# A change to a kernel

A Trainium2 kernel in Tile for eight cores. Each change is traced through the code before it is run; then its result is given, and at the end why.

## The inputs

From the reference program:

~~~python
D_MODEL = 1024
BATCH = 1
SEQ = 1024
DEPTH = 1
ATT_HEADS = 8
ATT_KV_HEADS = 2
ATT_HEAD_DIM = 64
ATT_WIDTH = ATT_HEADS * ATT_HEAD_DIM
WINDOW = 128
ATT_BLOCK = 128
N_BUCKETS = 32
MAX_DISTANCE = 128
ML_HEADS = 4
ML_DQK = 64
ML_DV = 128
ML_WIDTH = ML_HEADS * ML_DV
ML_CHUNK = 64
CONV_K = 4
D_MIX = ATT_WIDTH + ML_WIDTH
IN_SPLITS = [ATT_WIDTH, ATT_KV_HEADS * ATT_HEAD_DIM, ATT_KV_HEADS * ATT_HEAD_DIM,
             ML_HEADS * ML_DQK, ML_HEADS * ML_DQK, ML_WIDTH, ML_WIDTH, ML_HEADS, ML_HEADS]
N_IN = sum(IN_SPLITS)
SPLIT_POINTS = [int(v) for v in np.cumsum(IN_SPLITS)[:-1]]
N_GROUPS = 4
EXPERTS_PER_GROUP = 4
N_EXPERTS = N_GROUPS * EXPERTS_PER_GROUP
TOP_K = 2
D_FF_EXPERT = 512
EPS = 1e-6
kernel_name = "hymba_swa_mlstm_hier_moe"
_drawn_inputs = setup_float32
def setup_float32(seed: int = 0) -> dict:
    key = jax.random.key(0)
    ks = jax.random.split(key, 20)
    f32 = jnp.float32
    nrm = lambda k, shape, s: jax.random.normal(k, shape, f32) * s
    gate_b = jnp.concatenate([
        nrm(ks[9], (DEPTH, ML_HEADS), 0.1),
        jnp.linspace(3.0, 6.0, ML_HEADS, dtype=f32)[None, :] + nrm(ks[10], (DEPTH, ML_HEADS), 0.1)], axis=-1)
    return {
        "x": nrm(ks[0], (BATCH, SEQ, D_MODEL), 1.0),
        "rel_bias": nrm(ks[1], (N_BUCKETS, ATT_HEADS), 0.5),
        "norm_mix_g": 1.0 + nrm(ks[2], (DEPTH, D_MODEL), 0.02),
        "w_in": nrm(ks[3], (DEPTH, D_MODEL, N_IN), D_MODEL ** -0.5),
        "q_norm_g": 1.0 + nrm(ks[4], (DEPTH, ATT_HEAD_DIM), 0.02),
        "k_norm_g": 1.0 + nrm(ks[5], (DEPTH, ATT_HEAD_DIM), 0.02),
        "attn_sink": nrm(ks[6], (DEPTH, ATT_HEADS), 0.5),
        "conv_w": nrm(ks[7], (DEPTH, CONV_K, 2 * ML_HEADS * ML_DQK), CONV_K ** -0.5),
        "conv_b": nrm(ks[8], (DEPTH, 2 * ML_HEADS * ML_DQK), 0.02),
        "gate_b": gate_b,
        "mlstm_norm_g": 1.0 + nrm(ks[11], (DEPTH, ML_WIDTH), 0.02),
        "w_out": nrm(ks[12], (DEPTH, D_MIX, D_MODEL), D_MIX ** -0.5),
        "norm_ffn_g": 1.0 + nrm(ks[13], (DEPTH, D_MODEL), 0.02),
        "w_router_group": nrm(ks[14], (DEPTH, D_MODEL, N_GROUPS), D_MODEL ** -0.5),
        "b_router_group": nrm(ks[15], (DEPTH, N_GROUPS), 0.01),
        "w_router_expert": nrm(ks[16], (DEPTH, D_MODEL, N_EXPERTS), D_MODEL ** -0.5),
        "b_router_expert": nrm(ks[17], (DEPTH, N_EXPERTS), 0.01),
        "w_gate": nrm(ks[18], (DEPTH, N_EXPERTS, D_MODEL, D_FF_EXPERT), D_MODEL ** -0.5),
        "w_up": nrm(jax.random.fold_in(ks[18], 1), (DEPTH, N_EXPERTS, D_MODEL, D_FF_EXPERT), D_MODEL ** -0.5),
        "w_down": nrm(ks[19], (DEPTH, N_EXPERTS, D_FF_EXPERT, D_MODEL), D_FF_EXPERT ** -0.5),
    }
def setup_float32(seed=0):
    import zlib
    import numpy as np
    out = dict(_drawn_inputs(seed))
    spreads = {}
    factors = {'q_norm_g': 6.43,
     'k_norm_g': 6.996,
     'attn_sink': 64.0,
     'conv_b': 2.866,
     'mlstm_norm_g': 10.103,
     'b_router_group': 62.3,
     'b_router_expert': 14.593,
     'norm_ffn_g': 3.235}
    for name, (base, spread) in spreads.items():
        noise = np.random.default_rng([zlib.crc32(name.encode()), seed]).standard_normal(out[name].shape)
        drawn = base * np.exp(spread * noise) if base else spread * noise
        out[name] = __import__('jax').numpy.asarray(drawn.astype(out[name].dtype))
    for name, factor in factors.items():
        out[name] = (out[name] * factor).astype(out[name].dtype)
    return out
def setup_inputs():
    return {k: jnp.asarray(v).astype(jnp.bfloat16) for k, v in setup_float32(0).items()}
~~~

## The kernel

This version passes the check below. Parts that the changes do not touch are left out, as marked.

~~~python
# ... lines 1 to 5 stand in the diff
ACT = mybir.ActivationFunctionType
ALU = mybir.AluOpType
AX = mybir.AxisListType
BF = mybir.dt.bfloat16
F32 = mybir.dt.float32
I32 = mybir.dt.int32
U32 = mybir.dt.uint32
GROUPS = [list(range(8))]
NEG = -1.0e30
EPS = 1e-6
CAP = 256
def input_shard_spec():
# ... lines 18 to 52 stand in the diff
    oh = np.zeros((32, 384), np.float32)
    for i in range(384):
        d = int(dist[i])
        if 0 <= d < 128:
            if d < 16:
                b = d
            else:
                b = 16 + int(np.float32(np.log(np.float32(d) / np.float32(16)) / math.log(8.0)) * np.float32(16))
                b = min(b, 31)
            oh[b, i] = 1.0
    msk = np.where((dist >= 0) & (dist < 128), 0.0, NEG).astype(np.float32)
    return oh, np.broadcast_to(msk[None], (8, 384)).astype(np.float32)
def kernel(tc, ins, outs):
# ... lines 66 to 76 stand in the diff
        pc[c, :, 8] = 1.0 if c > 0 else 0.0
        pc[c, :, 9] = 0.0 if c > 0 else NEG
    pctab = nc.inline_tensor(pc, name="pctab")
    gr_d = nc.dram_tensor("gr_d", [8, 384], BF)
    t_all = nc.dram_tensor("t_all", [1024, 1024], BF)
    zbuf = nc.dram_tensor("zbuf", [1152, 1024], BF)
    with (
        tc.sbuf_pool(name="cst", bufs=1) as cp,
        tc.sbuf_pool(name="wts", bufs=1) as wp,
        tc.sbuf_pool(name="per", bufs=1) as gp,
        tc.psum_pool(name="psb", bufs=1) as pb,
    ):
# ... lines 89 to 117 stand in the diff
        ldw(0, 512)
        ldw(1792, 2304)
        gb_i = cp.tile([4, 1], BF, name="gb_i")
# ... lines 121 to 130 stand in the diff
        P.dma_start(out=mg[:], in_=ins["mlstm_norm_g"][0:1, :].to_broadcast([128, 512]))
        fg = cp.tile([128, 1024], BF, name="fg")
        P.dma_start(out=fg[:], in_=ins["norm_ffn_g"][0:1, :].to_broadcast([128, 1024]))
        rbias = cp.tile([128, 20], BF, name="rbias")
        P.dma_start(out=rbias[:, 0:4], in_=ins["b_router_group"][0:1, :].to_broadcast([128, 4]))
        P.dma_start(out=rbias[:, 4:20], in_=ins["b_router_expert"][0:1, :].to_broadcast([128, 16]))
# ... lines 137 to 170 stand in the diff
            psn[0] += 1
            return pb.tile(shape, dt, name=f"ps{psn[0]}", tag=tag, bufs=bufs)
        pp_ = ps([128, 32], BF, tag="a")
        T.transpose(pp_[:], prm[:], idb[0:32, 0:32])
        par = cp.tile([128, 32], F32, name="par")
# ... lines 176 to 219 stand in the diff
            n = 0
            for k in range(8):
                for h in (hi, lo):
                    T.matmul(pst, lhsT=W[:, k, c0:c0 + m], rhs=h[:, k, toks], start=(n == 0), stop=(n == 15))
                    n += 1
        def projR(pst, c0, w, b):
            n = 0
            for k in range(8):
                for h in (hi, lo):
# ... lines 229 to 237 stand in the diff
        ip = sp.tile([4, 128], F32, name="ip")
        fp = sp.tile([4, 128], F32, name="fp")
        V.tensor_tensor(ip[:], pgi[:], rbc[0:4, own], op=ALU.mult)
        V.tensor_tensor(fp[:], pgf[:], rbc[0:4, own], op=ALU.mult)
        V.tensor_scalar(ip[:], ip[:], gb_i[:], None, op0=ALU.add)
        V.tensor_scalar(fp[:], fp[:], gb_f[:], None, op0=ALU.add)
        af = sp.tile([4, 128], F32, name="af")
        V.scalar_tensor_tensor(af[:], fp[:], -1.0, fp[:], op0=ALU.mult, op1=ALU.max)
        A.activation(af[:], af[:], ACT.Exp, scale=-1.0)
        A.activation(af[:], af[:], ACT.Ln, bias=1.0)
        lf = sp.tile([4, 128], F32, name="lf")
# ... lines 249 to 257 stand in the diff
        pgt = ps([128, 128], tag="a")
        T.transpose(pgt[:], gt[:], idf)
        gT = sp.tile([128, 128], F32, name="gT")
        V.tensor_copy(gT[:], pgt[:])
        mloc = sp.tile([128, 4], F32, name="mloc")
# ... lines 263 to 273 stand in the diff
            A.activation(DT[:, sl], pd[:, sl], ACT.Exp, bias=gT[:, h:h + 1])
        qk = sp.tile([128, 4, 131], F32, name="qk")
        cv = sp.tile([128, 4, 128], F32, name="cv")
        en = sp.tile([128, 4, 128], F32, name="en")
# ... lines 278 to 284 stand in the diff
                m = mm * 2 + m2
                V.tensor_tensor(qk[:, m, :], pq[:, m2, :], rbc[:, halo], op=ALU.mult)
# ... lines 287 to 304 stand in the diff
        A.activation(vm[:, :, 0:128], pv[:].rearrange("p (h v) -> p h v", h=4), ACT.Copy, scale=rx[:, 1:2])
        kw = sp.tile([128, 4, 64], F32, name="kw")
        pk = ps([128, 2, 128], tag="a")
        for i in range(2):
            T.transpose(pk[:, i, :], qkT[:, 2 + i, :], idf)
        for h in range(4):
            V.tensor_scalar(kw[:, h, :], pk[:, h // 2, (h % 2) * 64:(h % 2) * 64 + 64], wsx[:, h:h + 1], None, op0=ALU.mult)
        ux = sp.tile([128, 2, 132], F32, name="ux")
        V.memset(ux[:, :, 131:132], 0.0)
        agr = sp.tile([4, 2], F32, name="agr")
        V.tensor_copy(agr[:, 0:1], cm[:, 127:128])
        V.tensor_copy(agr[:, 1:2], Fl[:, 127:128])
        for i in range(2):
            pu = ps([128, 132], tag="a")
            for h2 in range(2):
# ... lines 320 to 333 stand in the diff
            i, q0 = h // 2, (h % 2) * 64
            dst = pst if q0 == 0 else pst2
# ... lines 336 to 342 stand in the diff
            for h2 in range(2):
                h = 2 * i + h2
                T.matmul(pi_[:, h2, :], lhsT=SD[:, h, :], rhs=vm[:, h, :], start=True, stop=True)
            A.activation(ini[:, 2 * i:2 * i + 2, :], pi_[:], ACT.Copy)
        qkr = sp.tile([128, 12, 64], F32, name="qkr")
# ... lines 348 to 359 stand in the diff
        V.tensor_tensor(sq[:], qkr[:], qkr[:], op=ALU.mult)
        ssq = sp.tile([128, 12], F32, name="ssq")
        V.reduce_sum(ssq[:], sq[:], axis=AX.X)
        rsqrt(ssq[:], ssq[:], 1.0 / 64)
        V.tensor_tensor(qkr[:], qkr[:], ssq[:].unsqueeze(2).to_broadcast([128, 12, 64]), op=ALU.mult)
# ... lines 365 to 374 stand in the diff
            T.transpose(ptk[:, b * 128:b * 128 + 128], qkr[:, 8 + 2 * b:10 + 2 * b, :].rearrange("p h d -> p (h d)"), idf)
        A.activation(kT[:], ptk[:], ACT.Copy)
# ... lines 377 to 383 stand in the diff
                T.matmul(psc[bk][:, h2, :], lhsT=qT[q0:q0 + 64, j, :], rhs=kT[q0:q0 + 64, :], start=False, stop=(h2 == 1))
            V.reduce_max(mx[:, 2 * bk:2 * bk + 2], psc[bk][:], axis=AX.X)
# ... lines 386 to 389 left out
        V.tensor_tensor(es[:], sink[:], mx[:], op=ALU.subtract)
        A.activation(es[:], es[:], ACT.Exp)
        sm = sp.tile([128, 8], F32, name="sm")
        Pm = sp.tile([128, 8, 256], BF, name="Pm")
        for h in range(8):
            A.activation(Pm[:, h, :], psc[h // 2][:, h % 2, :], ACT.Exp, bias=nm[:, h:h + 1], accum_out=sm[:, h:h + 1])
        V.tensor_tensor(sm[:], sm[:], es[:], op=ALU.add)
        V.reciprocal(sm[:], sm[:])
        mix = gp.tile([128, 1024], F32, name="mix")
        PT = sp.tile([128, 16, 128], BF, name="PT")
        for h4 in range(4):
# ... lines 401 to 407 stand in the diff
            kv = (h // 4) * 64
            n = 0
            for b in range(2):
                for vv in (vhi, vlo):
# ... lines 412 to 432 stand in the diff
        nmsk = sp.tile([128, 8], F32, name="nmsk")
        V.tensor_scalar(nmsk[:], pcs[:, 0:8], -1.0, -NEG, op0=ALU.add, op1=ALU.mult)
        V.tensor_tensor(val[:], gm[:], pf[:], op=ALU.subtract)
        V.tensor_tensor(val[:], val[:], tot[:].unsqueeze(2).to_broadcast([128, 2, 8]), op=ALU.add)
        V.tensor_tensor(val[:], val[:], ua[:, :, :, 129], op=ALU.add)
        V.tensor_tensor(val[:], val[:], nmsk[:].unsqueeze(1).to_broadcast([128, 2, 8]), op=ALU.add)
        mi = sp.tile([128, 2], F32, name="mi")
        V.reduce_max(mi[:], val[:], axis=AX.X)
        V.tensor_tensor(mi[:], mi[:], tot[:], op=ALU.max)
        V.tensor_tensor(val[:], val[:], mi[:].unsqueeze(2).to_broadcast([128, 2, 8]), op=ALU.subtract)
        A.activation(val[:], val[:], ACT.Exp)
        ci = sp.tile([128, 2, 129], F32, name="ci")
        for i in range(2):
            V.tensor_scalar(ci[:, i, :], ua[:, i, 0, 0:129], val[:, i, 0:1], None, op0=ALU.mult)
# ... lines 447 to 454 stand in the diff
        V.tensor_tensor(mr[:], mfl[:], mloc[:], op=ALU.max)
        ex = sp.tile([128, 12], F32, name="ex")
        V.tensor_tensor(ex[:, 0:4], mfl[:], mr[:], op=ALU.subtract)
        V.tensor_tensor(ex[:, 4:8], mloc[:], mr[:], op=ALU.subtract)
        V.tensor_scalar(ex[:, 8:12], mr[:], -1.0, None, op0=ALU.mult)
        A.activation(ex[:], ex[:], ACT.Exp)
        nu = sp.tile([128, 4, 129], F32, name="nu")
        for h in range(4):
            i, q0 = h // 2, (h % 2) * 64
            pin = ps([128, 129], tag="a")
            T.matmul(pin[:], lhsT=qkT[q0:q0 + 64, i, :], rhs=ci[q0:q0 + 64, i, :], start=True, stop=True)
            A.activation(nu[:, h, :], pin[:], ACT.Copy, scale=ex[:, h:h + 1])
            V.scalar_tensor_tensor(nu[:, h, :], ini[:, h, :], ex[:, 4 + h:5 + h], nu[:, h, :], op0=ALU.mult, op1=ALU.add)
# ... lines 468 to 477 left out
        for h in range(4):
            V.scalar_tensor_tensor(mix[:, 512 + h * 128:640 + h * 128], nu[:, h, 0:128], ssh[:, h:h + 1], og[:, h * 128:h * 128 + 128], op0=ALU.mult, op1=ALU.mult)
        stk.close()
        stk = ExitStack()
        sp = stk.enter_context(tc.sbuf_pool(name="ph2", bufs=1, reuse_waits="tile"))
        kp = stk.enter_context(tc.sbuf_pool(name="wrk", bufs=2, reuse_waits="tile"))
        def split_T(src, name):
# ... lines 485 to 488 left out
            for half in range(2):
                sl = slice(half * 512, half * 512 + 512)
                A.activation(h_[:, sl], src[:, sl], ACT.Copy)
                V.tensor_tensor(l_[:, sl], src[:, sl], h_[:, sl], op=ALU.subtract)
                for a, aT in ((h_, hT), (l_, lT)):
# ... lines 494 to 500 stand in the diff
                        V.tensor_copy(aT[:, half * 4:half * 4 + 4, :], pt[:])
            return h_, hT, lT
# ... lines 503 to 514 stand in the diff
        rsqrt(ss2[:], ss2[:], 1.0 / 1024)
        tt = sp.tile([128, 1024], F32, name="tt")
        V.scalar_tensor_tensor(tt[:], x1[:], ss2[:], fg[:], op0=ALU.mult, op1=ALU.mult)
        th, thT, tlT = split_T(tt, "t_")
        plg = ps([128, 20], tag="a")
        n = 0
        for k in range(8):
            for m_ in (thT, tlT):
                T.matmul(plg[:], lhsT=m_[:, k, :], rhs=wr[:, k, :], start=(n == 0), stop=(n == 15))
                n += 1
        lg = sp.tile([128, 20], F32, name="lg")
        V.tensor_tensor(lg[:], plg[:], rbias[:], op=ALU.add)
# ... lines 527 to 543 left out
        V.tensor_tensor(dl[:], top[:, 1:2], top[:, 0:1], op=ALU.subtract)
        A.activation(dl[:], dl[:], ACT.Exp)
        V.scalar_tensor_tensor(w12[:, 0:1], dl[:], 1.0, gs[:], op0=ALU.add, op1=ALU.mult)
        V.reciprocal(w12[:, 0:1], w12[:, 0:1])
# ... lines 548 to 550 left out
        V.tensor_scalar(comb[:], emf, top[:, 0:1], w12[:, 0:1], op0=ALU.is_equal, op1=ALU.mult)
        V.tensor_scalar(c2[:], emf, top[:, 1:2], w12[:, 1:2], op0=ALU.is_equal, op1=ALU.mult)
        V.tensor_tensor(comb[:], comb[:], c2[:], op=ALU.add)
        call = sp.tile([128, 8, 16], F32, name="call")
        with tc.collective(replica_groups=GROUPS, shared_outs=[t_all[:, :], call[:]], sems=2) as cc:
            r0, r1 = cc.sems
            i0 = cc.remote_dma_broadcast_einops(t_all[:, :], th[:], remote_sem=r0, repeat="R p f -> S (R p) f")
# ... lines 558 to 578 stand in the diff
        V.reduce_max(cmx[:], cnt[:], axis=AX.X)
        cmi = sp.tile([128, 1], I32, name="cmi")
        V.tensor_copy(cmi[:], cmx[:])
        pos = sp.tile([128, 16], F32, name="pos")
# ... lines 583 to 589 stand in the diff
        V.tensor_scalar(tl[:], tl[:], -1.0, -128.0, op0=ALU.add, op1=ALU.mult)
        V.tensor_tensor(pm[:], pos[:], tl[:], op=ALU.add)
        thj = sp.tile([128, 16, 8], F32, name="thj")
# ... lines 593 to 607 stand in the diff
        for e in range(2):
            psl = ps([128, 24], tag="a")
# ... lines 610 to 616 stand in the diff
            V.tensor_copy(gidx[:, e, :], psl[:, 0:8])
            V.tensor_copy(wsl[:, e, :], psl[:, 8:16])
        def expert(e, j0):
            tg = kp.tile([128, 2, 1024], BF, name="tg")
            tT = kp.tile([128, 8, 256], BF, name="tT")
            for jj in range(2):
                P.indirect_dma_start(out=tg[:, jj, :], out_offset=None, in_=t_all[:, :], in_offset=bass.IndirectOffsetOnAxis(ap=gidx[:, e, j0 + jj:j0 + jj + 1].bitcast(U32), axis=0))
                for kk in range(2):
# ... lines 625 to 631 stand in the diff
                    else:
                        V.tensor_copy(dst, pt[:])
            hh = kp.tile([128, 4, 256], BF, name="hh")
            for f in range(4):
                pg = ps([128, 512], tag="s", bufs=4)
                for q, w in ((0, WG[e]), (1, WU[e])):
                    for k in range(8):
                        T.matmul(pg[:, q * 256:q * 256 + 256], lhsT=w[:, k, f * 128:f * 128 + 128], rhs=tT[:, k, :], start=(k == 0), stop=(k == 7))
                sg = kp.tile([128, 256], F32, name="sg")
                A.activation(sg[:], pg[:, 0:256], ACT.Silu)
                V.tensor_tensor(hh[:, f, :], sg[:], pg[:, 256:512], op=ALU.mult)
            for jj in range(2):
                yt = kp.tile([128, 1024], BF, name="yt")
                for nh in range(2):
# ... lines 646 to 662 left out
        yall = W[:, :, 0:1024]
        with tc.collective(replica_groups=GROUPS, shared_outs=[yall], sems=1) as cc:
            (rs,) = cc.sems
            inc = cc.remote_dma_broadcast_einops(yall, zbuf[0:1024, :], remote_sem=rs, rearrange="R (S t) d -> S t R d")
            cc.wait_inc(rs, inc, acquire=[yall])
        fin = sp.tile([128, 1024], BF, name="fin")
        for nh in range(2):
# ... lines 670 to 676 stand in the diff
            (rs,) = cc.sems
            inc = cc.remote_dma_broadcast_einops(fall, fin[:], remote_sem=rs, repeat="R p f -> S p R f")
            cc.wait_inc(rs, inc, acquire=[fall])
        S.dma_start(out=out[0].rearrange("(r p) d -> p r d", p=128), in_=fall)
        stk.close()
~~~

## The check

Each version is built for the chip and then run in the instruction-level simulator with its race detector on. The run must end, and the outputs must be finite and agree with the reference within bounds. A version can fail by a data race, a semaphore race, a deadlock, NaN or inf, wrong values, a read of memory that it has not written, or a refusal by the build. The simulator fills memory that was never written with NaN and refuses most reads of bytes that still belong to an earlier tile. Tile gives a tile its slot at its first write; tiles of one tag take their slots in the order in which the code first writes them, while other ready work may be reordered; a deadlock over slots is found when the kernel is built.

## Change 1, to the kernel above

~~~diff
--- before.py
+++ after.py
@@ -1,5 +1,6 @@
 import math
 from contextlib import ExitStack
+import ml_dtypes
 import numpy as np
 import concourse.bass as bass
 from concourse import mybir
@@ -18,35 +19,15 @@
     ex = (None, ("core_a", "core_b", "hbm"), None, None)
     return {"w_gate": ex, "w_up": ex, "w_down": ex}
 def _consts():
-    c = {}
     p = np.arange(128)
-    c["ident"] = np.eye(128)
-    c["flip"] = np.eye(128)[::-1]
-    c["ones"] = np.ones((128, 128))
-    c["tri"] = (p[:, None] < p[None, :]).astype(np.float64)
-    c["iota"] = np.broadcast_to(p[None, :], (128, 128))
-    c["tokid"] = p[:, None] + 128 * np.arange(8)[None, :]
-    c["j128"] = np.broadcast_to(128.0 * np.arange(8)[None, :], (128, 8))
-    c["pad"] = (1024 + p)[:, None]
-    sel = np.zeros((128, 4, 128))
+    big = np.concatenate([np.eye(128), np.eye(128)[::-1], (p[:, None] < p[None, :]).astype(np.float64)], 1)
+    small = np.zeros((4, 768), np.float32)
     for h in range(4):
-        sel[h, h, :] = -1.0
-    c["nsel"] = sel.reshape(128, 512)
-    selp = np.zeros((128, 2, 128))
+        small[h, h * 128:h * 128 + 128] = -1.0
     for i in range(2):
-        selp[2 * i, i, :64] = 1.0
-        selp[2 * i + 1, i, 64:] = 1.0
-    c["selp"] = selp.reshape(128, 256)
-    e = np.zeros((128, 2, 128))
-    e[0, 0, :] = 1.0
-    e[64, 1, :] = 1.0
-    c["e064"] = e.reshape(128, 256)
-    off, cols, arrs = {}, 0, []
-    for k, v in c.items():
-        off[k] = (cols, v.shape[1])
-        cols += v.shape[1]
-        arrs.append(np.asarray(v, np.float32))
-    return np.concatenate(arrs, 1), off
+        small[2 * i, 512 + i * 128:512 + i * 128 + 64] = 1.0
+        small[2 * i + 1, 512 + i * 128 + 64:512 + i * 128 + 128] = 1.0
+    return big.astype(ml_dtypes.bfloat16), small
 def _bucket_onehot():
     n = np.arange(384)
     dist = 255 - n
@@ -66,11 +47,11 @@
     nc = tc.nc
     out = outs[0]
     V, A, P, S, T = nc.vector, nc.scalar, nc.gpsimd, nc.sync, nc.tensor
-    carr, coff = _consts()
-    NCC = carr.shape[1]
-    ctab = nc.inline_tensor(carr, name="ctab")
+    cbig, csmall = _consts()
+    ctab = nc.inline_tensor(cbig, name="ctab")
+    stab = nc.inline_tensor(csmall, name="stab")
     oh, mskrow = _bucket_onehot()
-    ohtab = nc.inline_tensor(np.concatenate([oh, np.concatenate([mskrow, np.zeros((24, 384), np.float32)], 0)], 1), name="ohtab")
+    ohtab = nc.inline_tensor(np.concatenate([oh, np.concatenate([mskrow, np.zeros((24, 384), np.float32)], 0)], 1).astype(ml_dtypes.bfloat16), name="ohtab")
     pc = np.zeros((8, 128, 12), np.float32)
     for c in range(8):
         pc[c, :, :8] = (np.arange(8) < c).astype(np.float32)[None]
@@ -89,29 +70,31 @@
         stk = ExitStack()
         sp = stk.enter_context(tc.sbuf_pool(name="ph1", bufs=1))
         pid = S.partition_id()
+        W = wp.tile([128, 8, 2312], BF, name="W")
+        win = ins["w_in"][0].rearrange("(k p) n -> p k n", p=128)
+        def ldw(a, b):
+            return S.dma_start(out=W[:, :, a:b], in_=win[:, :, a:b])
         xr = gp.tile([128, 2, 1024], BF, name="xr")
         S.dma_start(out=xr[:, 1, :], in_=ins["x"][0, bass.ds(pid * 128, 128), :])
+        cst = cp.tile([128, 384], BF, name="cst")
+        A.dma_start(out=cst[:], in_=ctab[:, :])
+        prm = cp.tile([32, 128], BF, name="prm")
+        V.memset(prm[:], 0.0)
+        A.dma_start(out=prm[0:8, :], in_=ins["norm_mix_g"][0, :].rearrange("(k p) -> k p", p=128))
+        P.dma_start(out=prm[8:24, :], in_=ins["conv_w"][0].rearrange("j (m p) -> (j m) p", p=128))
+        P.dma_start(out=prm[24:28, :], in_=ins["conv_b"][0, :].rearrange("(m p) -> m p", p=128))
+        for c in range(2):
+            P.dma_start(out=prm[28:29, c * 64:c * 64 + 64], in_=ins["q_norm_g"][:, :])
+            P.dma_start(out=prm[29:30, c * 64:c * 64 + 64], in_=ins["k_norm_g"][:, :])
+        rb = cp.tile([32, 8], BF, name="rb")
+        A.dma_start(out=rb[:], in_=ins["rel_bias"][:, :])
+        ohs = cp.tile([32, 768], BF, name="ohs")
+        A.dma_start(out=ohs[:], in_=ohtab[:, :])
+        ldw(2304, 2312)
+        ldw(768, 1024)
         S.dma_start(out=xr[:, 0, :], in_=ins["x"][0, bass.ds(((pid + 7) % 8) * 128, 128), :])
         pcs = cp.tile([128, 12], F32, name="pcs")
         S.dma_start(out=pcs[:], in_=pctab[bass.ds(pid, 1), :, :].rearrange("o p f -> (o p) f"))
-        cst = cp.tile([128, NCC], F32, name="cst")
-        A.dma_start(out=cst[:], in_=ctab[:, :])
-        C = lambda n: cst[:, coff[n][0]:coff[n][0] + coff[n][1]]
-        prm = cp.tile([32, 128], BF, name="prm")
-        V.memset(prm[:], 0.0)
-        A.dma_start(out=prm[0:8, :], in_=ins["norm_mix_g"][0, :].rearrange("(k p) -> k p", p=128))
-        A.dma_start(out=prm[8:24, :], in_=ins["conv_w"][0].rearrange("j (m p) -> (j m) p", p=128))
-        A.dma_start(out=prm[24:28, :], in_=ins["conv_b"][0, :].rearrange("(m p) -> m p", p=128))
-        A.dma_start(out=prm[28:29, 0:64], in_=ins["q_norm_g"][:, :])
-        A.dma_start(out=prm[28:29, 64:128], in_=ins["q_norm_g"][:, :])
-        A.dma_start(out=prm[29:30, 0:64], in_=ins["k_norm_g"][:, :])
-        A.dma_start(out=prm[29:30, 64:128], in_=ins["k_norm_g"][:, :])
-        W = wp.tile([128, 8, 2312], BF, name="W")
-        win = ins["w_in"][0].rearrange("(k p) n -> p k n", p=128)
-        def ldw(a, b):
-            S.dma_start(out=W[:, :, a:b], in_=win[:, :, a:b])
-        ldw(2304, 2312)
-        ldw(768, 1024)
         ldw(1024, 1280)
         ldw(1280, 1792)
         ldw(512, 768)
@@ -121,10 +104,8 @@
         gb_f = cp.tile([4, 1], BF, name="gb_f")
         P.dma_start(out=gb_i[:], in_=ins["gate_b"][0, 0:4].rearrange("(h o) -> h o", o=1))
         P.dma_start(out=gb_f[:], in_=ins["gate_b"][0, 4:8].rearrange("(h o) -> h o", o=1))
-        rb = cp.tile([32, 8], BF, name="rb")
-        P.dma_start(out=rb[:], in_=ins["rel_bias"][:, :])
-        ohs = cp.tile([32, 768], F32, name="ohs")
-        P.dma_start(out=ohs[:], in_=ohtab[:, :])
+        sml = cp.tile([4, 768], F32, name="sml")
+        P.dma_start(out=sml[:], in_=stab[:, :])
         sink = cp.tile([128, 8], BF, name="sink")
         P.dma_start(out=sink[:], in_=ins["attn_sink"][0:1, :].to_broadcast([128, 8]))
         mg = cp.tile([128, 512], BF, name="mg")
@@ -137,34 +118,24 @@
         wr = cp.tile([128, 8, 20], BF, name="wr")
         P.dma_start(out=wr[:, :, 0:4], in_=ins["w_router_group"][0].rearrange("(k p) n -> p k n", p=128))
         P.dma_start(out=wr[:, :, 4:20], in_=ins["w_router_expert"][0].rearrange("(k p) n -> p k n", p=128))
-        WO = wp.tile([128, 8, 1024], BF, name="WO")
-        wo = ins["w_out"][0].rearrange("(k p) n -> p k n", p=128)
-        S.dma_start(out=WO[:, 4:8, :], in_=wo[:, 4:8, :])
-        S.dma_start(out=WO[:, 0:4, :], in_=wo[:, 0:4, :])
-        zt = cp.tile([128, 2048], BF, name="zt")
-        P.memset(zt[:], 0.0)
-        zv = zbuf[0:1024, :].rearrange("(a p two) d -> a p (two d)", p=128, two=2)
-        for i in range(4):
-            S.dma_start(out=zv[i], in_=zt[:])
-        WG, WU, WD = [], [], []
-        for e in range(2):
-            g = wp.tile([128, 8, 512], BF, name=f"wg{e}")
-            u = wp.tile([128, 8, 512], BF, name=f"wu{e}")
-            d = wp.tile([128, 4, 1024], BF, name=f"wd{e}")
-            S.dma_start(out=g[:], in_=ins["w_gate"][0, e].rearrange("(k p) n -> p k n", p=128))
-            S.dma_start(out=u[:], in_=ins["w_up"][0, e].rearrange("(k p) n -> p k n", p=128))
-            S.dma_start(out=d[:], in_=ins["w_down"][0, e].rearrange("(k p) n -> p k n", p=128))
-            WG.append(g), WU.append(u), WD.append(d)
-        idb = cp.tile([128, 128], BF, name="idb")
-        V.tensor_copy(idb[:], C("ident"))
-        idf = C("ident")
-        flip = cp.tile([128, 128], BF, name="flip")
-        V.tensor_copy(flip[:], C("flip"))
-        epst = cp.tile([128, 1], F32, name="epst")
-        V.memset(epst[:], EPS)
+        idb = cst[:, 0:128]
+        flip = cst[:, 128:256]
+        idft = cp.tile([128, 128], F32, name="idft")
+        V.tensor_copy(idft[:], idb)
+        idf = idft[:]
+        ones = cp.tile([128, 128], F32, name="ones")
+        V.memset(ones[:], 1.0)
+        onb = cp.tile([128, 128], BF, name="onb")
+        V.memset(onb[:], 1.0)
+        e064 = cp.tile([128, 256], F32, name="e064")
+        V.memset(e064[:], 0.0)
+        V.memset(e064[0:1, 0:128], 1.0)
+        V.memset(e064[64:65, 128:256], 1.0)
+        mh = cp.tile([128, 12], F32, name="mh")
+        V.memset(mh[:], -0.5)
         mskT = cp.tile([128, 128], BF, name="mskT")
         zero = cp.tile([128, 128], BF, name="zero")
-        P.memset(zero[:], 0.0)
+        V.memset(zero[:], 0.0)
         P.affine_select(out=mskT[:], in_=zero[:], pattern=[[1, 128]], compare_op=ALU.is_ge, fill=NEG, base=0, channel_multiplier=-1)
         psn = [0]
         def ps(shape, dt=F32, tag="a", bufs=2):
@@ -176,44 +147,45 @@
         V.tensor_copy(par[:], pp_[:])
         gg = cp.tile([128, 1], F32, name="gg")
         V.scalar_tensor_tensor(gg[:], par[:, 28:29], 0.125, par[:, 29:30], op0=ALU.mult, op1=ALU.mult)
-        ncb = cp.tile([128, 4], F32, name="ncb")
-        V.tensor_scalar(ncb[:], par[:, 24:28], -1.0, None, op0=ALU.mult)
-        ohb = cp.tile([32, 384], BF, name="ohb")
-        P.tensor_copy(ohb[:], ohs[:, 0:384])
         grp = ps([8, 384], tag="a")
-        T.matmul(grp[:], lhsT=rb[:], rhs=ohb[:], start=True, stop=True)
+        T.matmul(grp[:], lhsT=rb[:], rhs=ohs[:, 0:384], start=True, stop=True)
         grs = cp.tile([8, 384], BF, name="grs")
         V.tensor_tensor(grs[:], grp[:], ohs[0:8, 384:768], op=ALU.add)
-        P.dma_start(out=gr_d[:, :], in_=grs[:])
+        A.dma_start(out=gr_d[:, :], in_=grs[:])
         bias = cp.tile([128, 8, 256], BF, name="bias")
-        P.dma_start(out=bias[:], in_=bass.AP(tensor=gr_d, offset=0, ap=[[1, 128], [384, 8], [1, 256]]))
-        P.tensor_scalar(bias[:, :, 0:128], bias[:, :, 0:128], pcs[:, 9:10], None, op0=ALU.add)
+        S.dma_start(out=bias[:], in_=bass.AP(tensor=gr_d, offset=0, ap=[[1, 128], [384, 8], [1, 256]]))
+        V.tensor_scalar(bias[:, :, 0:128], bias[:, :, 0:128], pcs[:, 9:10], None, op0=ALU.add)
+        WO = wp.tile([128, 8, 1024], BF, name="WO")
+        wo = ins["w_out"][0].rearrange("(k p) n -> p k n", p=128)
+        S.dma_start(out=WO[:, 0:4, :], in_=wo[:, 0:4, :])
+        S.dma_start(out=WO[:, 4:8, :], in_=wo[:, 4:8, :])
         ssx = sp.tile([128, 2], F32, name="ssx")
         rx = sp.tile([128, 2], F32, name="rx")
         junk = gp.tile([128, 1024], F32, name="junk")
         for b in (1, 0):
             A.activation(junk[:], xr[:, b, :], ACT.Square, accum_out=ssx[:, b:b + 1])
         def rsqrt(dst, src, scale):
-            A.activation(dst, src, ACT.Ln, bias=epst[0:src.shape[0], :], scale=scale)
-            A.activation(dst, dst, ACT.Exp, scale=-0.5)
+            V.tensor_scalar(dst, src, scale, EPS, op0=ALU.mult, op1=ALU.add)
+            P.tensor_tensor(dst, dst, mh[:, 0:src.shape[1]], op=ALU.pow)
         rsqrt(rx[:], ssx[:], 1.0 / 1024)
         hi = sp.tile([128, 8, 256], BF, name="hi")
         lo = sp.tile([128, 8, 256], BF, name="lo")
         for b in (1, 0):
             for kk in range(2):
-                px = ps([128, 4, 128], BF, tag="a")
+                px = ps([128, 4, 128], BF, tag="s", bufs=4)
                 for k in range(4):
-                    T.transpose(px[:, k, :], xr[:, b, (kk * 4 + k) * 128:(kk * 4 + k + 1) * 128], idb[:])
-                for k in range(4):
-                    k8 = kk * 4 + k
-                    cs = slice(b * 128, b * 128 + 128)
-                    A.activation(hi[:, k8, cs], px[:, k, :], ACT.Copy, scale=par[:, k8:k8 + 1])
-                    V.scalar_tensor_tensor(lo[:, k8, cs], px[:, k, :], par[:, k8:k8 + 1], hi[:, k8, cs], op0=ALU.mult, op1=ALU.subtract)
+                    T.transpose(px[:, k, :], xr[:, b, (kk * 4 + k) * 128:(kk * 4 + k + 1) * 128], idb)
+                ks = slice(kk * 4, kk * 4 + 4)
+                cs = slice(b * 128, b * 128 + 128)
+                xg = sp.tile([128, 4, 128], F32, name="xg", bufs=2)
+                V.tensor_tensor(xg[:], px[:], par[:, ks].unsqueeze(2).to_broadcast([128, 4, 128]), op=ALU.mult)
+                A.activation(hi[:, ks, cs], xg[:], ACT.Copy)
+                V.tensor_tensor(lo[:, ks, cs], xg[:], hi[:, ks, cs], op=ALU.subtract)
         dg = sp.tile([128, 256], F32, name="dg")
         V.tensor_scalar(dg[:, 0:128], idf, rx[:, 0:1], pcs[:, 8:9], op0=ALU.mult, op1=ALU.mult)
         V.tensor_scalar(dg[:, 128:256], idf, rx[:, 1:2], None, op0=ALU.mult)
         prb = ps([128, 256], tag="a")
-        T.matmul(prb[:], lhsT=C("ones"), rhs=dg[:], start=True, stop=True)
+        T.matmul(prb[:], lhsT=ones[:], rhs=dg[:], start=True, stop=True)
         rbc = sp.tile([128, 256], F32, name="rbc")
         V.tensor_copy(rbc[:], prb[:])
         def projT(pst, c0, m, toks):
@@ -229,9 +201,9 @@
                     T.matmul(pst, lhsT=h[:, k, b * 128:b * 128 + 128], rhs=W[:, k, c0:c0 + w], start=(n == 0), stop=(n == 15))
                     n += 1
         own = slice(128, 256)
-        pgi = ps([4, 128], tag="a")
+        pgi = ps([4, 128], tag="b")
         projT(pgi[:], 2304, 4, own)
-        pgf = ps([4, 128], tag="a")
+        pgf = ps([4, 128], tag="b")
         projT(pgf[:], 2308, 4, own)
         gt = sp.tile([128, 128], F32, name="gt")
         V.memset(gt[:], 0.0)
@@ -249,9 +221,9 @@
         V.scalar_tensor_tensor(lf[:], fp[:], 0.0, af[:], op0=ALU.min, op1=ALU.subtract)
         Fl = sp.tile([4, 128], F32, name="Fl")
         cm = sp.tile([4, 128], F32, name="cm")
-        V.tensor_tensor_scan(Fl[:], C("ones")[0:4, :], lf[:], 0.0, op0=ALU.mult, op1=ALU.add)
+        V.tensor_tensor_scan(Fl[:], ones[0:4, :], lf[:], 0.0, op0=ALU.mult, op1=ALU.add)
         V.tensor_tensor(gt[0:4, :], ip[:], Fl[:], op=ALU.subtract)
-        V.tensor_tensor_scan(cm[:], C("ones")[0:4, :], gt[0:4, :], NEG, op0=ALU.mult, op1=ALU.max)
+        V.tensor_tensor_scan(cm[:], ones[0:4, :], gt[0:4, :], NEG, op0=ALU.mult, op1=ALU.max)
         V.tensor_copy(gt[32:36, :], Fl[:])
         V.tensor_copy(gt[64:68, :], cm[:])
         V.tensor_scalar(gt[96:100, :], gt[0:4, :], cm[:, 127:128], None, op0=ALU.subtract)
@@ -263,11 +235,12 @@
         V.tensor_tensor(mloc[:], gT[:, 32:36], gT[:, 64:68], op=ALU.add)
         wsx = sp.tile([128, 4], F32, name="wsx")
         A.activation(wsx[:], gT[:, 96:100], ACT.Exp)
+        V.tensor_scalar(wsx[:], wsx[:], 1.0 / 32, None, op0=ALU.mult)
         pd = ps([128, 512], tag="a")
         for h in range(4):
             sl = slice(h * 128, h * 128 + 128)
-            T.matmul(pd[:, sl], lhsT=C("nsel")[0:4, sl], rhs=cm[:], start=True, stop=False)
-            T.matmul(pd[:, sl], lhsT=idb[:], rhs=mskT[:], start=False, stop=True)
+            T.matmul(pd[:, sl], lhsT=sml[:, sl], rhs=cm[:], start=True, stop=False)
+            T.matmul(pd[:, sl], lhsT=idb, rhs=mskT[:], start=False, stop=True)
         DT = sp.tile([128, 512], F32, name="DT")
         for h in range(4):
             sl = slice(h * 128, h * 128 + 128)
@@ -278,7 +251,7 @@
         qkT = sp.tile([128, 4, 128], F32, name="qkT")
         halo = slice(125, 256)
         for mm in range(2):
-            pq = ps([128, 2, 131], tag="a")
+            pq = ps([128, 2, 131], tag="b")
             for m2 in range(2):
                 projT(pq[:, m2, :], 768 + (mm * 2 + m2) * 128, 128, halo)
             for m2 in range(2):
@@ -287,18 +260,13 @@
                 for j in range(4):
                     wj = par[:, 8 + j * 4 + m:9 + j * 4 + m]
                     if j == 0:
-                        V.tensor_scalar(cv[:, m, :], qk[:, m, j:j + 128], wj, None, op0=ALU.mult)
+                        V.tensor_scalar(cv[:, m, :], qk[:, m, j:j + 128], wj, par[:, 24 + m:25 + m], op0=ALU.mult, op1=ALU.add)
                     else:
                         V.scalar_tensor_tensor(cv[:, m, :], qk[:, m, j:j + 128], wj, cv[:, m, :], op0=ALU.mult, op1=ALU.add)
-                A.activation(en[:, m, :], cv[:, m, :], ACT.Exp, bias=ncb[:, m:m + 1], scale=-1.0)
             sl = slice(mm * 2, mm * 2 + 2)
-            sc = 8.0 if mm == 0 else 1.0
-            V.tensor_scalar(en[:, sl, :], en[:, sl, :], 1.0, sc, op0=ALU.add, op1=ALU.mult)
-            V.reciprocal(en[:, sl, :], en[:, sl, :])
-            for m2 in range(2):
-                m = mm * 2 + m2
-                V.scalar_tensor_tensor(qkT[:, m, :], cv[:, m, :], par[:, 24 + m:25 + m], en[:, m, :], op0=ALU.add, op1=ALU.mult)
-        pv = ps([128, 512], tag="a")
+            A.activation(en[:, sl, :], cv[:, sl, :], ACT.Tanh, scale=0.5)
+            V.scalar_tensor_tensor(qkT[:, sl, :], en[:, sl, :], 1.0, cv[:, sl, :], op0=ALU.add, op1=ALU.mult)
+        pv = ps([128, 512], tag="b")
         projR(pv[:], 1280, 512, 1)
         vm = sp.tile([128, 4, 129], F32, name="vm")
         V.memset(vm[:, :, 128:129], 1.0)
@@ -320,14 +288,31 @@
                 h = 2 * i + h2
                 T.matmul(pu[h2 * 64:h2 * 64 + 64, 0:129], lhsT=kw[:, h, :], rhs=vm[:, h, :], start=True, stop=True)
             pa = ps([128, 2], tag="a")
-            T.matmul(pa[:], lhsT=C("selp")[0:4, i * 128:i * 128 + 128], rhs=agr[:], start=True, stop=True)
+            T.matmul(pa[:], lhsT=sml[:, 512 + i * 128:640 + i * 128], rhs=agr[:], start=True, stop=True)
             A.activation(ux[:, i, 0:129], pu[:, 0:129], ACT.Copy)
             V.tensor_copy(ux[:, i, 129:131], pa[:])
         uall = sp.tile([128, 8, 264], F32, name="uall")
         with tc.collective(replica_groups=GROUPS, shared_outs=[uall[:]], sems=1) as cc:
             (rs,) = cc.sems
-            inc = cc.remote_dma_broadcast_einops(uall[:], ux[:].rearrange("p a b -> p (a b)"), remote_sem=rs, repeat="R p f -> S p R f")
+            inc = st_send = cc.remote_dma_broadcast_einops(uall[:], ux[:].rearrange("p a b -> p (a b)"), remote_sem=rs, repeat="R p f -> S p R f")
             cc.wait_inc(rs, inc, acquire=[uall[:]])
+        def after(inst, dep):
+            tc.add_manual_dep(inst.ins, dep.ins.name, mybir.DependencyInfo(mybir.DependencyClass.Sync, mybir.DependencyReason.DATA), reason="pace")
+        WG, WU, WD = [], [], []
+        for e in range(2):
+            g = wp.tile([128, 8, 512], BF, name=f"wg{e}")
+            u = wp.tile([128, 8, 512], BF, name=f"wu{e}")
+            d = wp.tile([128, 4, 1024], BF, name=f"wd{e}")
+            for t_, n_ in ((g, "w_gate"), (u, "w_up"), (d, "w_down")):
+                i_ = S.dma_start(out=t_[:], in_=ins[n_][0, e].rearrange("(k p) n -> p k n", p=128))
+                if e == 0 and n_ == "w_gate":
+                    after(i_, cc.last_trigger)
+            WG.append(g), WU.append(u), WD.append(d)
+        zt = cp.tile([128, 2048], BF, name="zt")
+        V.memset(zt[:], 0.0)
+        zv = zbuf[0:1024, :].rearrange("(a p two) d -> a p (two d)", p=128, two=2)
+        for i in range(4):
+            S.dma_start(out=zv[i], in_=zt[:])
         pst = ps([128, 512], tag="a")
         pst2 = ps([128, 512], tag="a")
         for h in range(4):
@@ -336,7 +321,7 @@
             T.matmul(dst[:, i * 128:i * 128 + 128], lhsT=qkT[q0:q0 + 64, 2 + i, :], rhs=qkT[q0:q0 + 64, i, :], start=True, stop=True)
         SD = sp.tile([128, 4, 128], F32, name="SD")
         for par_, src in ((0, pst), (1, pst2)):
-            V.tensor_tensor(SD[:, par_::2, :], src[:, 0:256].rearrange("p (i t) -> p i t", i=2), DT[:].rearrange("p (h t) -> p h t", h=4)[:, par_::2, :], op=ALU.mult)
+            V.scalar_tensor_tensor(SD[:, par_::2, :], src[:, 0:256].rearrange("p (i t) -> p i t", i=2), 1.0 / 32, DT[:].rearrange("p (h t) -> p h t", h=4)[:, par_::2, :], op0=ALU.mult, op1=ALU.mult)
         ini = sp.tile([128, 4, 129], F32, name="ini")
         for i in range(2):
             pi_ = ps([128, 2, 129], tag="a")
@@ -348,12 +333,12 @@
         vhi = sp.tile([128, 2, 128], BF, name="vhi")
         vlo = sp.tile([128, 2, 128], BF, name="vlo")
         for b in range(2):
-            pkv = ps([128, 256], tag="a")
+            pkv = ps([128, 256], tag="b")
             projR(pkv[:], 512, 256, b)
             A.activation(qkr[:, 8 + 2 * b:10 + 2 * b, :], pkv[:, 0:128].rearrange("p (h d) -> p h d", h=2), ACT.Copy, scale=rx[:, b:b + 1])
             A.activation(vhi[:, b, :], pkv[:, 128:256], ACT.Copy, scale=rx[:, b:b + 1])
             V.scalar_tensor_tensor(vlo[:, b, :], pkv[:, 128:256], rx[:, b:b + 1], vhi[:, b, :], op0=ALU.mult, op1=ALU.subtract)
-        pqa = ps([128, 512], tag="a")
+        pqa = ps([128, 512], tag="b")
         projR(pqa[:], 0, 512, 1)
         A.activation(qkr[:, 0:8, :], pqa[:].rearrange("p (h d) -> p h d", h=8), ACT.Copy, scale=rx[:, 1:2])
         sq = sp.tile([128, 12, 64], F32, name="sq")
@@ -365,10 +350,8 @@
         qT = sp.tile([128, 4, 128], F32, name="qT")
         kT = sp.tile([128, 256], F32, name="kT")
         ptq = ps([128, 4, 128], tag="a")
-        qpk = sp.tile([128, 4, 2, 64], F32, name="qpk")
-        P.tensor_copy(qpk[:], qkr[:, 0:8, :].rearrange("p (c j) d -> p j c d", c=2))
         for j in range(4):
-            T.transpose(ptq[:, j, :], qpk[:, j, :, :].rearrange("p c d -> p (c d)"), idf)
+            T.transpose(ptq[:, j, :], qkr[:, j:8:4, :], idf)
         V.tensor_scalar(qT[:], ptq[:], gg[:], None, op0=ALU.mult)
         ptk = ps([128, 256], tag="a")
         for b in range(2):
@@ -377,7 +360,7 @@
         psc = [ps([128, 2, 256], tag="s", bufs=4) for _ in range(4)]
         mx = sp.tile([128, 8], F32, name="mx")
         for bk in range(4):
-            T.matmul(psc[bk][:], lhsT=flip[:], rhs=bias[:, 2 * bk:2 * bk + 2, :], start=True, stop=False)
+            T.matmul(psc[bk][:], lhsT=flip, rhs=bias[:, 2 * bk:2 * bk + 2, :], start=True, stop=False)
             for h2 in range(2):
                 h = 2 * bk + h2
                 q0, j = (h // 4) * 64, h % 4
@@ -401,7 +384,7 @@
             ptp = ps([128, 4, 128], BF, tag="a")
             for h2 in range(2):
                 for b in range(2):
-                    T.transpose(ptp[:, h2 * 2 + b, :], Pm[:, h4 * 2 + h2, b * 128:b * 128 + 128], idb[:])
+                    T.transpose(ptp[:, h2 * 2 + b, :], Pm[:, h4 * 2 + h2, b * 128:b * 128 + 128], idb)
             V.tensor_copy(PT[:, h4 * 4:h4 * 4 + 4, :], ptp[:])
         pat = ps([128, 8, 64], tag="a")
         for h in range(8):
@@ -412,21 +395,20 @@
                     T.matmul(pat[:, h, :], lhsT=PT[:, h * 2 + b, :], rhs=vv[:, b, kv:kv + 64], start=(n == 0), stop=(n == 3))
                     n += 1
         V.tensor_tensor(mix[:, 0:512].rearrange("p (h d) -> p h d", h=8), pat[:], sm[:].unsqueeze(2).to_broadcast([128, 8, 64]), op=ALU.mult)
-        po = ps([128, 512], tag="a")
+        po = ps([128, 512], tag="b")
         projR(po[:], 1792, 512, 1)
-        nrx = sp.tile([128, 1], F32, name="nrx")
-        V.tensor_scalar(nrx[:], rx[:, 1:2], -1.0, None, op0=ALU.mult)
+        hrx = sp.tile([128, 1], F32, name="hrx")
+        V.tensor_scalar(hrx[:], rx[:, 1:2], 0.5, None, op0=ALU.mult)
         og = sp.tile([128, 512], F32, name="og")
-        A.activation(og[:], po[:], ACT.Exp, scale=nrx[:])
-        V.tensor_scalar(og[:], og[:], 1.0, None, op0=ALU.add)
-        V.reciprocal(og[:], og[:])
-        V.tensor_tensor(og[:], og[:], mg[:], op=ALU.mult)
+        A.activation(og[:], po[:], ACT.Tanh, scale=hrx[:])
+        V.tensor_scalar(mg[:], mg[:], 0.5, None, op0=ALU.mult)
+        V.scalar_tensor_tensor(og[:], og[:], 1.0, mg[:], op0=ALU.add, op1=ALU.mult)
         ua = uall[:].rearrange("p s (i c) -> p i s c", i=2)
         gm = sp.tile([128, 2, 8], F32, name="gm")
         V.tensor_tensor(gm[:], ua[:, :, :, 130], pcs[:, 0:8].unsqueeze(1).to_broadcast([128, 2, 8]), op=ALU.mult)
         pf = sp.tile([128, 2, 8], F32, name="pf")
         for i in range(2):
-            V.tensor_tensor_scan(pf[:, i, :], C("ones")[:, 0:8], gm[:, i, :], 0.0, op0=ALU.mult, op1=ALU.add)
+            V.tensor_tensor_scan(pf[:, i, :], ones[:, 0:8], gm[:, i, :], 0.0, op0=ALU.mult, op1=ALU.add)
         tot = sp.tile([128, 2], F32, name="tot")
         V.tensor_copy(tot[:], pf[:, :, 7])
         val = sp.tile([128, 2, 8], F32, name="val")
@@ -447,8 +429,8 @@
             for s in range(1, 7):
                 V.scalar_tensor_tensor(ci[:, i, :], ua[:, i, s, 0:129], val[:, i, s:s + 1], ci[:, i, :], op0=ALU.mult, op1=ALU.add)
         pmi = ps([128, 4], tag="a")
-        T.matmul(pmi[:, 0:2], lhsT=C("e064")[:, 0:128], rhs=mi[:], start=True, stop=True)
-        T.matmul(pmi[:, 2:4], lhsT=C("e064")[:, 128:256], rhs=mi[:], start=True, stop=True)
+        T.matmul(pmi[:, 0:2], lhsT=e064[:, 0:128], rhs=mi[:], start=True, stop=True)
+        T.matmul(pmi[:, 2:4], lhsT=e064[:, 128:256], rhs=mi[:], start=True, stop=True)
         mfl = sp.tile([128, 4], F32, name="mfl")
         V.tensor_tensor(mfl[:].rearrange("p (i two) -> p two i", two=2), pmi[:].rearrange("p (two i) -> p two i", two=2), gT[:, 32:36].rearrange("p (i two) -> p two i", two=2), op=ALU.add)
         mr = sp.tile([128, 4], F32, name="mr")
@@ -494,7 +476,7 @@
                     pt = ps([128, 4, 128], BF, tag="a")
                     for k in range(4):
                         c0 = half * 512 + k * 128
-                        T.transpose(pt[:, k, :], a[:, c0:c0 + 128], idb[:])
+                        T.transpose(pt[:, k, :], a[:, c0:c0 + 128], idb)
                     if a is h_:
                         A.activation(aT[:, half * 4:half * 4 + 4, :], pt[:], ACT.Copy)
                     else:
@@ -503,12 +485,12 @@
         _, mhT, mlT = split_T(mix, "mx_")
         x1 = gp.tile([128, 1024], F32, name="x1")
         px1 = [ps([128, 512], tag="s", bufs=4) for _ in range(2)]
+        for kh in range(2):
+            for nh in range(2):
+                for k in range(kh * 4, kh * 4 + 4):
+                    for m_ in (mhT, mlT):
+                        T.matmul(px1[nh][:], lhsT=m_[:, k, :], rhs=WO[:, k, nh * 512:nh * 512 + 512], start=(k == 0 and m_ is mhT), stop=(k == 7 and m_ is mlT))
         for nh in range(2):
-            n = 0
-            for k in range(8):
-                for m_ in (mhT, mlT):
-                    T.matmul(px1[nh][:], lhsT=m_[:, k, :], rhs=WO[:, k, nh * 512:nh * 512 + 512], start=(n == 0), stop=(n == 15))
-                    n += 1
             V.tensor_tensor(x1[:, nh * 512:nh * 512 + 512], px1[nh][:], xr[:, 1, nh * 512:nh * 512 + 512], op=ALU.add)
         ss2 = sp.tile([128, 1], F32, name="ss2")
         A.activation(junk[:], x1[:], ACT.Square, accum_out=ss2[:])
@@ -558,21 +540,29 @@
             i1 = cc.remote_dma_broadcast_einops(call[:], comb[:], remote_sem=r1, repeat="R p f -> S p R f")
             cc.wait_inc(r0, i0, acquire=[t_all[:, :]])
             cc.wait_inc(r1, i1, acquire=[call[:]])
+        io = sp.tile([128, 128], F32, name="io")
+        P.iota(io[:], [[1, 128]], base=0, channel_multiplier=0, allow_small_or_imprecise_dtypes=True)
+        tokid = sp.tile([128, 8], F32, name="tokid")
+        P.iota(tokid[:], [[128, 8]], base=0, channel_multiplier=1, allow_small_or_imprecise_dtypes=True)
+        j128 = sp.tile([128, 8], F32, name="j128")
+        P.iota(j128[:], [[128, 8]], base=0, channel_multiplier=0, allow_small_or_imprecise_dtypes=True)
+        padc = sp.tile([128, 1], F32, name="padc")
+        P.iota(padc[:], [[1, 1]], base=1024, channel_multiplier=1, allow_small_or_imprecise_dtypes=True)
         pidv = V.partition_id()
         my = sp.tile([128, 2, 8], F32, name="my")
         V.tensor_copy(my[:].rearrange("p e s -> p s e"), call[:, :, bass.ds(pidv * 2, 2)])
-        mk = sp.tile([128, 2, 8], F32, name="mk")
+        mk = sp.tile([128, 2, 8], BF, name="mk")
         V.tensor_scalar(mk[:], my[:], 0.0, None, op0=ALU.is_gt)
-        cmk = sp.tile([128, 2, 8], F32, name="cmk")
+        cmk = sp.tile([128, 2, 8], BF, name="cmk")
         for e in range(2):
-            V.tensor_tensor_scan(cmk[:, e, :], C("ones")[:, 0:8], mk[:, e, :], 0.0, op0=ALU.mult, op1=ALU.add)
-        cex = sp.tile([128, 2, 8], F32, name="cex")
+            V.tensor_tensor_scan(cmk[:, e, :], onb[:, 0:8], mk[:, e, :], 0.0, op0=ALU.mult, op1=ALU.add)
+        cex = sp.tile([128, 2, 8], BF, name="cex")
         V.tensor_tensor(cex[:], cmk[:], mk[:], op=ALU.subtract)
         ppos = ps([128, 16], tag="a")
-        T.matmul(ppos[:], lhsT=C("tri"), rhs=mk[:].rearrange("p e s -> p (e s)"), start=True, stop=False)
-        T.matmul(ppos[:], lhsT=C("ones"), rhs=cex[:].rearrange("p e s -> p (e s)"), start=False, stop=True)
+        T.matmul(ppos[:], lhsT=cst[:, 256:384], rhs=mk[:].rearrange("p e s -> p (e s)"), start=True, stop=False)
+        T.matmul(ppos[:], lhsT=onb[:], rhs=cex[:].rearrange("p e s -> p (e s)"), start=False, stop=True)
         pcn = ps([128, 16], tag="a")
-        T.matmul(pcn[:], lhsT=C("ones"), rhs=cmk[:].rearrange("p e s -> p (e s)"), start=True, stop=True)
+        T.matmul(pcn[:], lhsT=onb[:], rhs=cmk[:].rearrange("p e s -> p (e s)"), start=True, stop=True)
         cnt = sp.tile([128, 2], F32, name="cnt")
         V.tensor_copy(cnt[:], pcn[:].rearrange("p (e s) -> p e s", e=2)[:, :, 7])
         cmx = sp.tile([128, 1], F32, name="cmx")
@@ -583,7 +573,7 @@
         V.scalar_tensor_tensor(pos[:], mk[:].rearrange("p e s -> p (e s)"), -4096.0, ppos[:], op0=ALU.mult, op1=ALU.add)
         V.tensor_scalar(pos[:], pos[:], 4096.0, None, op0=ALU.add)
         gej = sp.tile([128, 16, 8], F32, name="gej")
-        V.tensor_tensor(gej[:], pos[:].unsqueeze(2).to_broadcast([128, 16, 8]), C("j128").unsqueeze(1).to_broadcast([128, 16, 8]), op=ALU.is_ge)
+        V.tensor_tensor(gej[:], pos[:].unsqueeze(2).to_broadcast([128, 16, 8]), j128[:].unsqueeze(1).to_broadcast([128, 16, 8]), op=ALU.is_ge)
         tl = sp.tile([128, 16], F32, name="tl")
         V.reduce_sum(tl[:], gej[:], axis=AX.X)
         pm = sp.tile([128, 16], F32, name="pm")
@@ -593,15 +583,15 @@
         V.tensor_tensor(thj[:, :, 0:7], gej[:, :, 0:7], gej[:, :, 1:8], op=ALU.subtract)
         V.tensor_copy(thj[:, :, 7:8], gej[:, :, 7:8])
         tv = sp.tile([128, 16, 3], F32, name="tv")
-        V.tensor_copy(tv[:, 0:8, 0], C("tokid"))
-        V.tensor_copy(tv[:, 8:16, 0], C("tokid"))
+        V.tensor_copy(tv[:, 0:8, 0], tokid[:])
+        V.tensor_copy(tv[:, 8:16, 0], tokid[:])
         V.tensor_copy(tv[:, :, 1], my[:].rearrange("p e s -> p (e s)"))
         V.memset(tv[:, :, 2:3], 1.0)
         vals = sp.tile([128, 16, 3, 8], F32, name="vals")
         for q in range(3):
             V.tensor_tensor(vals[:, :, q, :], thj[:], tv[:, :, q].unsqueeze(2).to_broadcast([128, 16, 8]), op=ALU.mult)
         ohm = sp.tile([128, 16, 128], F32, name="ohm")
-        V.tensor_tensor(ohm[:], C("iota").unsqueeze(1).to_broadcast([128, 16, 128]), pm[:].unsqueeze(2).to_broadcast([128, 16, 128]), op=ALU.is_equal)
+        V.tensor_tensor(ohm[:], io[:].unsqueeze(1).to_broadcast([128, 16, 128]), pm[:].unsqueeze(2).to_broadcast([128, 16, 128]), op=ALU.is_equal)
         sidx = sp.tile([128, 2, 8], I32, name="sidx")
         gidx = sp.tile([128, 2, 8], I32, name="gidx")
         wsl = sp.tile([128, 2, 8], F32, name="wsl")
@@ -610,7 +600,7 @@
             for s in range(8):
                 T.matmul(psl[:], lhsT=ohm[:, e * 8 + s, :], rhs=vals[:, e * 8 + s, :, :].rearrange("p a b -> p (a b)"), start=(s == 0), stop=(s == 7))
             em1 = sp.tile([128, 8], F32, name=f"em1_{e}")
-            V.tensor_scalar(em1[:], psl[:, 16:24], -1.0, C("pad"), op0=ALU.add, op1=ALU.mult)
+            V.tensor_scalar(em1[:], psl[:, 16:24], -1.0, padc[:], op0=ALU.add, op1=ALU.mult)
             fi = sp.tile([128, 8], F32, name=f"fi_{e}")
             V.tensor_tensor(fi[:], psl[:, 0:8], em1[:], op=ALU.subtract)
             V.tensor_copy(sidx[:, e, :], fi[:])
@@ -625,7 +615,7 @@
                     pt = ps([128, 4, 128], BF, tag="a")
                     for k in range(4):
                         c0 = (kk * 4 + k) * 128
-                        T.transpose(pt[:, k, :], tg[:, jj, c0:c0 + 128], idb[:])
+                        T.transpose(pt[:, k, :], tg[:, jj, c0:c0 + 128], idb)
                     dst = tT[:, kk * 4:kk * 4 + 4, jj * 128:jj * 128 + 128]
                     if kk == 0:
                         A.activation(dst, pt[:], ACT.Copy)
@@ -670,7 +660,7 @@
             sl = slice(nh * 512, nh * 512 + 512)
             pf_ = ps([128, 512], tag="s", bufs=4)
             for r in range(8):
-                T.matmul(pf_[:], lhsT=idb[:], rhs=yall[:, r, sl], start=(r == 0), stop=(r == 7))
+                T.matmul(pf_[:], lhsT=idb, rhs=yall[:, r, sl], start=(r == 0), stop=(r == 7))
             V.tensor_tensor(fin[:, sl], pf_[:], x1[:, sl], op=ALU.add)
         fall = W[:, :, 1024:2048]
         with tc.collective(replica_groups=GROUPS, shared_outs=[fall], sems=1) as cc:
~~~

### Trace

1. Inventory, in diff order.
- `_consts` now returns a bf16 `[128,384]` table (ident, flip, tri) and an f32 `[4,768]` table; `ohtab` becomes bf16.
- The head loads are reordered over the S, A and P queues; `ohs` is bf16, `sml` is new.
- The `WO`, `zt` and `WG/WU/WD` loads move later. `idft`, `ones`, `onb`, `e064`, `mh` are new; `epst`, `ncb`, `ohb` go.
- `gr_d` is written by A and read by S. `rsqrt` becomes V multiply-add plus P `pow`.
- `px` goes to tag "s", and `xg` is new. `pgi,pgf,pq,pv,pkv,pqa,po` go to the new tag "b".
- Convolution and output gate use Tanh, with 1/32 in `wsx` and `SD`.
- `after(...)` adds a manual edge; `qpk` is dropped; the `px1` loops are reordered.
- Iotas replace constant columns; `mk,cmk,cex` become bf16.

2. Constants. For h=0, `small[0,0:128]=-1`; for h=3, `small[3,384:512]=-1`, as in the old `nsel`. For i=1, `small[2,640:704]=1` and `small[3,704:768]=1`, and the reader takes `sml[:, 512 + i * 128:640 + i * 128]`, which is 640:768. K is 4 on both sides. `cst[:, 256:384]` is tri. 0, 1 and -1 are exact in bf16. `e064` gets its ones at partitions 0 and 64 after the whole-tile memset. These agree.

3. First reads of new names. `idb` and `flip` are slices of `cst`, written by the A DMA; `idft` is written by `tensor_copy` before `idf` is used; `ones`, `onb`, `mh` are memset whole. `sml` is filled by P in f32 from f32, so no cast. The HWDGE copies into `cst`, `ohs`, `rb` and `prm` are bf16 to bf16; the Trainium skill ties casting to GpSimd, and none is asked for here. `prm` rows 0:30 are loaded over the memset and rows 30:32 keep zero.

4. Is `gr_d` now a race, with A writing and S reading? The write and the read name the same DRAM tensor. Tile records dependences by access history; `zbuf` is likewise a plain DRAM tensor, zeroed on S before the collective reads it. The last index read is 127 + 7·384 + 255 = 3070, below 3072. With the dependence tracked, a completion wait separates the two queues.

5. `rsqrt`: V computes `src*scale+EPS`, then `P.tensor_tensor(dst, dst, mh[:, 0:src.shape[1]], op=ALU.pow)`. The printed widths are 2, 12 and 1, within `mh`'s 12. Operands are in SBUF, so GpSimd's lack of PSUM access does not matter. The base is at least about 1e-6, so the result is finite. The Trainium skill does not say whether GpSimd's elementwise op takes pow; this stays a small risk. The call in the omitted normalisation lines is not visible.

6. Convolution scale. `cv` now begins as `qk*w0 + b`, with two f32 pointer scalars of one dtype. Then `(tanh(cv/2)+1)*cv` is 2·silu. Formerly q was silu/8 and k was silu. Now the score is 4·qk, times 1/32 is qk/8, as before. For the state, `kw` = 2k·w/32 = k·w/16, and times 2q in `pin` gives qk/8. The denominator is column 128 of the same product, so it scales alike. The printed use of `wsx` is `kw` alone, written after the scaling. Values agree.

7. Output gate: sigmoid(z) = 0.5(1+tanh(z/2)), with `hrx` = 0.5·rx and `mg` halved once. Halving bf16 is exact. It matches.

8. PSUM banks. Tags a (2), s (4) and b (2) make 8 of 8. The down-projection's tag in `expert` is left out, so the total cannot be fully closed. Slot order in "b": `pgi`, `pgf`, `pq`, `pq`, `pv`, `pkv`, `pkv`, `pqa`, `po`. `pgi` and `pgf` hold both slots until multiplied by `rbc`, which comes through `prb` in "a" and does not need "b". `pq` 0 waits only for that. `po` at the end is read by an ACTIVATE needing only `hrx`. In "s" the four `px` are drained into `xg` before the `psc` tiles take the slots. In "a", `pst` and `pst2` are written and read as a pair. No ring of waits forms.

9. `xg` has two slots for four trips: trip 2 waits for trip 0's Copy and subtract, both already issued behind their own inputs. SBUF: `cst` falls from 6724 to 768 bytes, `xg` adds 4096, `sml` 3072, `idft`, `ones`, `onb` and `e064` 2304; `ohs` falls by 1536, `ohb` frees 768 and `qpk` 2048. No growth of note.

10. Can `after(i_, cc.last_trigger)` hang? The first `w_gate` load on S waits for the send trigger. The trigger needs `ux`, hence W columns 768:1792 and 2304:2312, `x` and `pcs`, all loaded on S earlier. `bias` and `WO` also precede it. No send input stands behind the paced load. The argument order, instruction first and the other's name second, fits the documented call; whether `last_trigger` exists is not shown.

11. Transposing `qkr[:, j:8:4, :]`: j=0 gives heads 0 and 4, j=3 gives 3 and 7, what `qpk` packed. Dim 0 alone carries partitions. Does a 3-D input suit the transpose? It has 128 columns in all, and a matmul elsewhere already takes a 3-D `rhs`; the shape check itself is not printed.

12. `px1`: kh=0 opens both groups at k=0 with `m_ is mhT`; kh=1 closes at k=7 with `mlT`. Both groups are open together, but two live tiles never share a bank, so one's `first_mm` cannot clear the other's bits.

13. Routing in bf16: `mk` is 0/1, `cmk` and `cex` reach at most 8, exact. `ppos` accumulates in f32 PSUM. The iotas give p+128s, 128j and 1024+p, equal to the old columns, and flag imprecise dtypes explicitly. A bf16 scan output might meet a low-precision check of the builder; the printed text does not settle it.

14. Weighing. Values, slots and orders close. The riskiest new access is the paced weight load on S, closed by every load that feeds `ux` standing ahead of it. The residue is builder acceptance: pow on GpSimd, the 3-D transpose, the bf16 scan and the bank total. The forecast is a pass.

Verdict before the run: it passes the check (chance of passing: 70 in 100).

### Result

The version was refused by the build.

~~~text
AssertionError: matmul: the stationary operand (lhsT) lowers to [[768, 128], [256, 2], [1, 64]], which must be a [K, M] pattern with exactly one free dimension (got 3 dims including the partition dim); slice or rearrange lhsT so its free dims merge (the compiler back end: "RHS AP can only have one free dimension")
~~~

## Trying a fix

The build refuses a stationary operand lowered to [[768, 128], [256, 2], [1, 64]]. That is `qkr[:, j:8:4, :]`: 12·64 = 768 elements per partition, then heads j and j+4, 4·64 = 256 apart, then 64 elements. The transpose takes its data as lhsT, which allows one free dimension, and a step of 256 over runs of 64 cannot merge. Change 1 set this off by dropping `qpk`. Step 11 left the shape check open, leaning on a 3-D `rhs`, the moving operand. A repair can place heads j and j+4 side by side. Writing `qkr` in that order as `pqa` is copied out does so without bringing the packing copy back. The other printed stationary operands have one free dimension.

~~~diff
--- before.py
+++ after.py
@@ -341,5 +341,6 @@
         pqa = ps([128, 512], tag="b")
         projR(pqa[:], 0, 512, 1)
-        A.activation(qkr[:, 0:8, :], pqa[:].rearrange("p (h d) -> p h d", h=8), ACT.Copy, scale=rx[:, 1:2])
+        for c in range(2):
+            A.activation(qkr[:, c:8:2, :], pqa[:, c * 256:c * 256 + 256].rearrange("p (h d) -> p h d", h=4), ACT.Copy, scale=rx[:, 1:2])
         sq = sp.tile([128, 12, 64], F32, name="sq")
         V.tensor_tensor(sq[:], qkr[:], qkr[:], op=ALU.mult)
@@ -352,5 +353,5 @@
         ptq = ps([128, 4, 128], tag="a")
         for j in range(4):
-            T.transpose(ptq[:, j, :], qkr[:, j:8:4, :], idf)
+            T.transpose(ptq[:, j, :], qkr[:, 2 * j:2 * j + 2, :].rearrange("p h d -> p (h d)"), idf)
         V.tensor_scalar(qT[:], ptq[:], gg[:], None, op0=ALU.mult)
         ptk = ps([128, 256], tag="a")
~~~

Head 4c+j now lands at position 2j+c, so positions 2j and 2j+1 form 128 contiguous elements, the form that `ptk` already transposes. `ssq` works per position, and `qT` keeps head j in rows 0:64 and head 4+j in rows 64:128. No tile is added. The refusal may have hidden later ones: the bf16 scan, the PSUM total with tag "b", or a race. These remain the main risk, so a pass is likely but not sure. Chance of passing: 76 in 100.

The patched version passed the check.

The run confirms that the check accepts both hunks of the patch and the rest of change 1; the patched version was not run on a chip. The patch cures the fault for the check and keeps `qpk` dropped. It gives up the single ACTIVATE out of `pqa`, which becomes two. The multiply by `ssq` could also have written the new head order, into a tile of its own. No run tested either hunk alone.

## Why change 1 failed

The rule that decides the case comes from the message: lhsT must be a `[K, M]` pattern with exactly one free dimension. Two free dimensions of more than one element each merge only where the outer step equals the inner step times the inner count. Before the change the `qpk` copy supplied this: it packed each pair of heads side by side, so its `"p c d -> p (c d)"` view was contiguous.

On a chip. The build refuses this version, so no program exists and nothing reaches a chip.

The trace in hindsight. Step 11 went wrong. It worked out the right heads, asked whether a 3-D input suits the transpose, and answered with "a matmul elsewhere already takes a 3-D `rhs`". That compares the wrong operand, since the transpose's data is its lhsT. It noted that the shape check is not printed, yet let what is allowed for one operand stand as evidence for the other.

The printed code gave the warning. The neighbouring transpose flattens `qkr[:, 8 + 2 * b:10 + 2 * b, :]` with `"p h d -> p (h d)"`, the removed line flattened `qpk` likewise, and the added one is the only printed transpose of a slice whose free dimensions do not merge. Writing out the steps would have shown it. Step 14 then listed the 3-D transpose only as residue.

Pow on GpSimd, the bf16 scan and the bank total, the rest of that residue, stand in the patched version too, which passed.

To carry over. When a change gives a matmul a new lhsT slice, or a PE transpose a new input, as the removal of a packing copy does, write the steps as [step, count] and check that the free dimensions merge into one; the transpose's data is the stationary operand too, and a multi-dimensional `rhs` elsewhere proves nothing about it.
